# A change to a kernel

A Trainium2 kernel in Tile. Each change is traced through the code before it is run; then its result is given, and at the end why.

## The inputs

From the reference program:

~~~python
D_MODEL = 1024
BATCH = 1
SEQ = 1024
DEPTH = 2
N_MIXERS = 2
N_ATTN_LAYERS = (DEPTH + 1) // 2
N_SGU_LAYERS = DEPTH // 2
N_HEADS = 16
N_KV_HEADS = 4
HEAD_DIM = 64
Q_PER_KV = N_HEADS // N_KV_HEADS
WINDOW = 128
BLOCK = 128
Q_DIM = N_HEADS * HEAD_DIM
KV_DIM = N_KV_HEADS * HEAD_DIM
QKV_DIM = Q_DIM + 2 * KV_DIM
ALIBI_MAX_BIAS = 8.0
CHUNK = 128
SGU_HALF = 3 * D_MODEL
N_SGU_GROUPS = 8
SGU_GROUP_DIM = SGU_HALF // N_SGU_GROUPS
D_FF = 2816
CONV_WIDTH = 3
EPS = 1e-6
kernel_name = "hybrid_swa_sgu_convffn_trunk"
_drawn_inputs = setup_inputs
def setup_inputs(seed: int = 0) -> dict:
    key = jax.random.key(seed)
    ks = jax.random.split(key, 24)
    f32 = jnp.float32
    def nrm(k, shape, scale):
        return jax.random.normal(k, shape, f32) * scale
    nA, nB = N_ATTN_LAYERS, N_SGU_LAYERS
    return {
        "x": nrm(ks[0], (BATCH, SEQ, D_MODEL), 1.0),
        "attn_w_qkv": nrm(ks[1], (nA, D_MODEL, QKV_DIM), D_MODEL ** -0.5),
        "attn_b_qkv": nrm(ks[2], (nA, QKV_DIM), 0.02),
        "attn_sinks": nrm(ks[3], (nA, N_HEADS), 1.0),
        "attn_w_o": nrm(ks[4], (nA, Q_DIM, D_MODEL), Q_DIM ** -0.5),
        "attn_b_o": nrm(ks[5], (nA, D_MODEL), 0.02),
        "sgu_w_in": nrm(ks[6], (nB, D_MODEL, 2 * SGU_HALF), D_MODEL ** -0.5),
        "sgu_ln_g": 1.0 + nrm(ks[7], (nB, SGU_HALF), 0.05),
        "sgu_ln_b": nrm(ks[8], (nB, SGU_HALF), 0.02),
        "sgu_w_s": nrm(ks[9], (nB, N_SGU_GROUPS, CHUNK, CHUNK), CHUNK ** -0.5),
        "sgu_b_s": 1.0 + nrm(ks[10], (nB, N_SGU_GROUPS, CHUNK), 0.05),
        "sgu_w_out": nrm(ks[11], (nB, SGU_HALF, D_MODEL), SGU_HALF ** -0.5),
        "ffn_w_in": nrm(ks[12], (DEPTH, D_MODEL, 2 * D_FF), D_MODEL ** -0.5),
        "ffn_conv_w": nrm(ks[13], (DEPTH, CONV_WIDTH, D_FF), CONV_WIDTH ** -0.5),
        "ffn_conv_b": nrm(ks[14], (DEPTH, D_FF), 0.02),
        "ffn_w_out": nrm(ks[15], (DEPTH, D_FF, D_MODEL), D_FF ** -0.5),
        "norm_mix_pre": 1.0 + nrm(ks[16], (DEPTH, D_MODEL), 0.05),
        "norm_mix_post": 1.0 + nrm(ks[17], (DEPTH, D_MODEL), 0.05),
        "norm_ffn_pre": 1.0 + nrm(ks[18], (DEPTH, D_MODEL), 0.05),
        "norm_ffn_post": 1.0 + nrm(ks[19], (DEPTH, D_MODEL), 0.05),
    }
def setup_inputs(seed=0):
    import zlib
    import numpy as np
    out = dict(_drawn_inputs(seed))
    spreads = {}
    factors = {'sgu_ln_g': 3.713, 'sgu_ln_b': 21.816, 'ffn_conv_b': 3.548, 'sgu_b_s': 4.823}
    for name, (base, spread) in spreads.items():
        noise = np.random.default_rng([zlib.crc32(name.encode()), seed]).standard_normal(out[name].shape)
        drawn = base * np.exp(spread * noise) if base else spread * noise
        out[name] = __import__('jax').numpy.asarray(drawn.astype(out[name].dtype))
    for name, factor in factors.items():
        out[name] = (out[name] * factor).astype(out[name].dtype)
    return out
~~~

## The kernel

This version passes the check below. Parts that the changes do not touch are left out, as marked.

~~~python
from collections import deque
from contextlib import ExitStack
import concourse.bass as bass
import concourse.tile as tile
from concourse import mybir
from concourse.masks import make_identity
from concourse._compat import with_exitstack
F32 = mybir.dt.float32
F32R = mybir.dt.float32r
AF = mybir.ActivationFunctionType
ALU = mybir.AluOpType
P = 128
D = 1024
S = 1024
KC = D // P
NT = S // P
HALF = 512
NHEAD = 16
QD = 1024
KVD = 256
HD = 64
SGH = 3072
NG = 8
DFF = 2816
EPS = 1e-6
NEG = -1.0e30
GRP = 2
PLAIN_FFN = 1
PLAIN_V = 2
V = lambda nc: nc.vector
G = lambda nc: nc.gpsimd
EN = dict(t1=V, t2=V, t3=G, t4=G)
LOP = 3
@with_exitstack
def trunk_kernel(
    ctx: ExitStack,
    tc: tile.TileContext,
    x, w_qkv, b_qkv, sinks, w_o, b_o,
    sw_in, ln_g, ln_b, w_s, b_s, sw_out,
    fw_in, conv_w, conv_b, fw_out,
    n_mix_pre, n_mix_post, n_ffn_pre, n_ffn_post,
    out,
):
# ... lines 44 to 46 left out
    const = ctx.enter_context(tc.tile_pool(name="const", bufs=1))
    hp = ctx.enter_context(tc.tile_pool(name="hp", bufs=1))
    accp = ctx.enter_context(tc.tile_pool(name="accp", bufs=NT))
    rawp = ctx.enter_context(tc.tile_pool(name="rawp", bufs=2))
    wp = ctx.enter_context(tc.tile_pool(name="wp", bufs=8))
    tap = ctx.enter_context(tc.tile_pool(name="tap", bufs=8))
    work = ctx.enter_context(tc.tile_pool(name="work", bufs=3))
    xnp = ctx.enter_context(tc.tile_pool(name="xnp", bufs=4))
    gainp = ctx.enter_context(tc.tile_pool(name="gainp", bufs=1))
    tiny = ctx.enter_context(tc.tile_pool(name="tiny", bufs=4))
    dram = ctx.enter_context(tc.tile_pool(name="dram", bufs=1, space=bass.MemoryType.DRAM))
    psum = ctx.enter_context(tc.tile_pool(name="psum", bufs=4, space=bass.MemoryType.PSUM))
    pso = ctx.enter_context(tc.tile_pool(name="pso", bufs=2, space=bass.MemoryType.PSUM))
    pst = ctx.enter_context(tc.tile_pool(name="pst", bufs=2, space=bass.MemoryType.PSUM))
    def mm_bank():
        return psum.tile([P, HALF], F32, name="mm", tag="mm")
    def out_bank():
        return pso.tile([P, HALF], F32, name="ob", tag="ob")
    def tr_bank():
        return pst.tile([P, HALF], F32, name="tb", tag="tb")
    ident = const.tile([P, P], F32, name="ident")
    make_identity(nc, ident)
    mhalf = const.tile([P, NT], F32, name="mhalf")
    nc.gpsimd.memset(mhalf, -0.5)
    def columns(name, rows):
        stage = work.tile([P, D], F32, name="stage", tag="work")
        n = 0
        for r in rows:
            dst = stage[n:n + r.shape[0], :P]
            if len(r.shape) == 3:
                dst = dst.rearrange("r (i d) -> r i d", i=r.shape[1])
            nc.sync.dma_start(out=dst, in_=r)
            n += r.shape[0]
        t = mm_bank()
        nc.tensor.transpose(out=t[:, :n], in_=stage[:n, :P], identity=ident[:n, :n])
        sb = const.tile([P, n], F32, name=name)
        nc.scalar.copy(out=sb, in_=t[:, :n])
        return sb
    cws, lncols = [], []
    def bcast(name, row, n, pool):
        t = pool.tile([P, n], F32, name=name, tag=name)
        nc.sync.dma_start(out=t, in_=row.partition_broadcast(P))
        return t
    lo_turn = [0]
    def unit(src_aps, shape):
        raw = rawp.tile(shape, F32, name="raw", tag="raw")
        for sl, src in src_aps:
            nc.sync.dma_start(out=raw[sl], in_=src)
        hi = wp.tile(shape, F32R, name="whi", tag="w")
        lo = wp.tile(shape, F32R, name="wlo", tag="w")
        nc.scalar.copy(out=hi, in_=raw)
        lo_turn[0] += 1
        eng = nc.gpsimd if lo_turn[0] % LOP == 0 else nc.vector
        eng.tensor_tensor(out=lo, in0=raw, in1=hi.bitcast(F32), op=ALU.subtract)
        return hi, lo
    ALLS = (slice(None),)
    def in_unit(w, col):
        return unit([(ALLS, w[:, col:col + P].rearrange("(c p) n -> p c n", p=P))], [P, KC, P])
    def out_unit(src_aps):
        return unit(src_aps, [P, D])
    def passes(hi, lo, mhi, mlo):
        return ((hi, mhi), (hi, mlo), (lo, mhi))
    def in_proj(wu, h, half, parts=1):
        ps = mm_bank()
        m = HALF // parts
        for i in range(parts):
            cs = slice(i * m, (i + 1) * m)
            n = 0
            for k in range(KC):
                for a, b in passes(*wu, *h[half]):
                    nc.tensor.matmul(ps[:, cs], a[:, k, :], b[:, k, cs], start=n == 0, stop=n == 3 * KC - 1)
                    n += 1
        return ps
    def half_of(i):
        return slice(i * HALF, (i + 1) * HALF)
    def tok(t):
        return slice(t * P, (t + 1) * P)
    def split_act(pool, src, half_cols):
        hi = pool.tile([P, half_cols], F32R, name="ahi", tag="act")
        lo = pool.tile([P, half_cols], F32R, name="alo", tag="act")
        nc.scalar.copy(out=hi, in_=src)
        nc.vector.tensor_tensor(out=lo, in0=src, in1=hi.bitcast(F32), op=ALU.subtract)
        return hi, lo
    def rstd_of(ss, scale, n=1):
        r = tiny.tile([P, n], F32, name="rstd", tag="rstd")
        nc.gpsimd.tensor_scalar(out=r, in0=ss, scalar1=scale, scalar2=EPS, op0=ALU.mult, op1=ALU.add)
        nc.gpsimd.tensor_tensor(out=r, in0=r, in1=mhalf[:, :n], op=ALU.pow)
        return r
    def rms(src, junk):
        ss = tiny.tile([P, 1], F32, name="ss", tag="ss")
        if len(junk.shape) == 3:
            src = src.rearrange("p (k q) -> p k q", q=P)
        nc.scalar.activation(junk, src, AF.Square, accum_out=ss)
        return rstd_of(ss, 1.0 / D)
    def new_half(i):
        return (hp.tile([P, KC, HALF], F32R, name=f"hhi{i}", tag=f"hhi{i}"),
                hp.tile([P, KC, HALF], F32R, name=f"hlo{i}", tag=f"hlo{i}"))
    deferred = deque()
    def poke(keep=0):
        if len(deferred) > keep:
            deferred.popleft()()
    def flush(keep=0):
        while len(deferred) > keep:
            poke(keep)
    def new_xn():
        flush(3)
        return xnp.tile([P, D], F32, name="xn", tag="xn")
    def h_slots(h, t):
        if len(h) == t // 4:
            h.append(new_half(t // 4))
        return [a[:, :, tok(t % 4)] for a in h[t // 4]]
    def pre_norm(xt, xn, g, h, t):
        hhi, hlo = h_slots(h, t)
        r = rms(xt, hlo)
        nc.vector.scalar_tensor_tensor(out=xn, in0=xt, scalar=r, in1=g, op0=ALU.mult, op1=ALU.mult)
        def transposes():
            for q in range(2):
                tp = tr_bank().rearrange("p (k q) -> p k q", q=P)
                ks = slice(4 * q, 4 * q + 4)
                for k in range(4):
                    nc.tensor.transpose(out=tp[:, k, :], in_=xn[:, tok(4 * q + k)], identity=ident)
                nc.scalar.copy(out=hhi[:, ks], in_=tp)
                nc.vector.tensor_tensor(out=hlo[:, ks], in0=tp, in1=hhi.bitcast(F32)[:, ks], op=ALU.subtract)
        deferred.append(transposes)
    class Sub:
        def __init__(self, x_src, x_dst, g_post, g_pre, bias=None):
            self.x_src, self.x_dst = x_src, x_dst
            self.acc = [None] * NT
            self.bias = bias
            self.gpost = bcast("gpost", g_post, D, gainp)
            self.gpre = None if g_pre is None else bcast("gpre", g_pre, D, gainp)
            self.h = []
            self.banks = 0
        def bank(self):
            self.banks += 1
            return out_bank() if self.bias is not None or self.banks % 3 == 0 else mm_bank()
        def xtile(self, t):
            if self.gpre is not None:
                xt = work.tile([P, D], F32, name="xt", tag="work")
            else:
                if t % 4 == 0:
                    self.xh = [hp.tile([P, 2, D], F32, name="xh", tag=tag) for tag in
                               (("hhi0", "hlo0") if t == 0 else ("hhi1", "hlo1"))]
                xt = self.xh[t // 2 % 2][:, t % 2, :]
            nc.sync.dma_start(out=xt, in_=self.x_src[tok(t), :])
            return xt
        def add(self, chunks, t, last):
            first = self.acc[t] is None
            final = self.gpre is None
            if last:
                xt, y = self.xtile(t), new_xn()
                junk = new_xn() if final else h_slots(self.h, t)[0]
                ss = tiny.tile([P, 2], F32, name="ss2", tag="ss2")
            if first:
                self.acc[t] = accp.tile([P, D], F32, name="acc", tag="acc")
# ... lines 202 to 222 left out
            if last:
                ms = tiny.tile([P, 2], F32, name="ms", tag="ms")
# ... lines 225 to 228 left out
                r = tiny.tile([P, 1], F32, name="rstd", tag="rstd")
                nc.gpsimd.tensor_tensor(out=r, in0=ms[:, 1:2], in1=mhalf[:, :1], op=ALU.pow)
                for cs in ([half_of(0), half_of(1)] if final else [slice(0, D)]):
                    nc.vector.scalar_tensor_tensor(out=xt[:, cs], in0=y[:, cs], scalar=r, in1=xt[:, cs],
                                                   op0=ALU.mult, op1=ALU.add)
                    nc.sync.dma_start(out=self.x_dst[tok(t), cs], in_=xt[:, cs])
                if not final:
                    pre_norm(xt, y, self.gpre, self.h, t)
    def attention(x_src, x_dst, g_in, g_post, g_pre):
        with tc.tile_pool(name="attn", bufs=1) as ap, tc.tile_pool(name="attn2", bufs=2) as ap2, \
                tc.tile_pool(name="aact", bufs=4) as aact:
            h = []
            xts = []
            def load_x(t):
                xt = accp.tile([P, D], F32, name="x0", tag="acc")
                nc.sync.dma_start(out=xt, in_=x_src[tok(t), :])
                xts.append(xt)
            load_x(0)
            gin = bcast("gpre", g_in, D, gainp)
            load_x(1)
            pre_norm(xts[0], new_xn(), gin, h, 0)
            wv = [unit([(ALLS, w_qkv[0, half_of(kk), QD + KVD:].rearrange("(c p) n -> p c n", p=P))],
                       [P, 4, KVD]) for kk in range(2)]
            pre_norm(xts[1], new_xn(), gin, h, 1)
            vb = work.tile([P, D], F32, name="vb", tag="work")[:, :KVD]
            nc.sync.dma_start(out=vb, in_=b_qkv[0, QD + KVD:].partition_broadcast(P))
            qrow = b_qkv[0, 0:QD].rearrange("(p i r d) -> p r i d", p=2, i=2, r=4)
            cols = columns("att_cols", [b_qkv[0, QD:QD + KVD].rearrange("(c d) -> c d", d=P)] +
                           [qrow[p] for p in range(2)])
            kb = ap.tile([P, 2], F32, name="kb")
            nc.vector.tensor_scalar(out=kb, in0=cols[:, 0:2], scalar1=HD ** -0.5, scalar2=None, op0=ALU.mult)
            sk = bcast("sk", sinks[0], NHEAD, ap)
            dist = ap.tile([P, 2 * P], F32, name="dist")
            nc.gpsimd.iota(dist, pattern=[[-1, 2 * P]], base=P, channel_multiplier=1,
                           allow_small_or_imprecise_dtypes=True)
            nc.gpsimd.affine_select(out=dist, in_=dist, compare_op=ALU.is_ge, fill=-NEG, base=P,
                                    pattern=[[-1, 2 * P]], channel_multiplier=1)
            nc.gpsimd.affine_select(out=dist, in_=dist, compare_op=ALU.is_ge, fill=-NEG, base=-1,
                                    pattern=[[1, 2 * P]], channel_multiplier=-1)
            vt2 = [tap.tile([P, 4, KVD], F32, name="vt", tag="ta") for _ in range(2)]
            vt = [vt2[t // 4][:, t % 4, :] for t in range(NT)]
            def v_proj(t):
                ps = mm_bank()
                hhi, hlo = h[t // 4]
                sl = tok(t % 4)
                n = 0
                for k in range(KC):
                    for a, b in passes(hhi, hlo, *wv[k // 4]):
                        nc.tensor.matmul(ps[:, :KVD], a[:, k, sl], b[:, k % 4, :], start=n == 0, stop=n == 23)
                        n += 1
                nc.vector.tensor_tensor(out=vt[t], in0=ps[:, :KVD], in1=vb, op=ALU.add)
            kz = [[tap.tile([P, 2, HALF], F32R, name="kz", tag="ta") for _ in range(2)] for _ in range(2)]
            for halves in kz:
                for z in halves:
                    for i in range(2):
                        nc.gpsimd.memset(z.bitcast(F32)[(1 - i) * HD:(2 - i) * HD, i, :], 0.0)
            ku, qu, qt = {}, {}, {}
            qs = [tap.tile([P, 2, HALF], F32R, name="qt", tag="ta") for _ in range(2)]
            def heads(c):
                return 8 * (c // 4) + c % 4, 8 * (c // 4) + 4 + c % 4
            def k_proj(p, half):
                if half == 0:
                    ku[p] = in_unit(w_qkv[0], QD + p * P)
                ps = in_proj(ku[p], h, half)
                kt = ap.tile([P, HALF], F32, name="kt")
                nc.scalar.activation(kt, ps, AF.Identity, bias=kb[:, p:p + 1], scale=HD ** -0.5)
                khi, klo = kz[half]
                for i in range(2):
                    rows = slice(i * HD, (i + 1) * HD)
                    nc.scalar.copy(out=khi[rows, i, :], in_=kt[rows])
                    nc.vector.tensor_tensor(out=klo[rows, i, :], in0=kt[rows], in1=khi.bitcast(F32)[rows, i, :],
                                            op=ALU.subtract)
            def q_proj(c, half):
                if half == 0:
                    qu[c] = unit([((slice(None), slice(None), slice(i * HD, (i + 1) * HD)),
                                   w_qkv[0, :, hd * HD:(hd + 1) * HD].rearrange("(c p) n -> p c n", p=P))
                                  for i, hd in enumerate(heads(c))], [P, KC, P])
                ps = in_proj(qu[c], h, half)
                qhi, qlo = qs[half][:, 0, :], qs[half][:, 1, :]
                nc.scalar.activation(qhi, ps, AF.Identity, bias=cols[:, 2 + c:3 + c])
                nc.vector.scalar_tensor_tensor(out=qlo, in0=ps, scalar=cols[:, 2 + c:3 + c], in1=qhi.bitcast(F32),
                                               op0=ALU.add, op1=ALU.subtract)
                qt[c, half] = qhi, qlo
            def keys0(b, n):
                return P if 2 * b + n == 0 else 0
            bias, kept = {}, {}
            def scores(c, b):
                p, r = c // 4, c % 4
                if b == 0:
                    bias[c] = ap2.tile([P, 2, 2 * P], F32, name="bias")
                    for i in range(2):
                        nc.vector.tensor_scalar(out=bias[c][:, i, :], in0=dist,
                                                scalar1=-(2.0 ** (-8.0 * (heads(c)[i] + 1) / NHEAD)),
                                                scalar2=None, op0=ALU.mult)
                sp = [tr_bank().rearrange("p (i k) -> p i k", i=2) for _ in range(2)]
                for n in range(2):
                    t = 2 * b + n
                    blocks = [kb for kb in (t - 1, t) if kb >= 0]
                    runs = [[kb] for kb in blocks] if t == 4 else [blocks]
                    for run in runs:
                        k0 = (run[0] - t + 1) * P
                        out_cols = sp[n][:, :, k0:k0 + P * len(run)]
                        key_cols = slice(run[0] % 4 * P, run[0] % 4 * P + P * len(run))
                        ms = passes(*qt[c, b // 2], *kz[run[0] // 4])
                        for m, (q, k) in enumerate(ms):
                            nc.tensor.matmul(out_cols, q[:, tok(t % 4)], k[:, :, key_cols],
                                             start=m == 0, stop=m == len(ms) - 1)
                pr = xnp.tile([P, D], F32, name="pr", tag="xn").rearrange("p (i n k) -> p i n k", i=2, n=2)
                mx = tiny.tile([P, 2, 2], F32, name="mx", tag="mx")
                for i in range(2):
                    for n in range(2):
                        k0 = keys0(b, n)
                        nc.vector.tensor_tensor_reduce(
                            out=pr[:, i, n, k0:], in0=sp[n][:, i, k0:], in1=bias[c][:, i, k0:],
                            op0=ALU.add, op1=ALU.max, scale=1.0, scalar=NEG, accum_out=mx[:, i, n:n + 1])
                skb = sk[:, 8 * p + r:8 * p + r + 5:4].unsqueeze(2).broadcast_to([P, 2, 2])
                nm = tiny.tile([P, 2, 2], F32, name="nm", tag="nm")
                nc.vector.tensor_tensor(out=mx, in0=mx, in1=skb, op=ALU.max)
                nc.vector.tensor_scalar(out=nm, in0=mx, scalar1=-1.0, scalar2=None, op0=ALU.mult)
                es = tiny.tile([P, 2, 2], F32, name="es", tag="es")
                nc.vector.tensor_tensor(out=es, in0=skb, in1=mx, op=ALU.subtract)
                den = tiny.tile([P, 2, 2], F32, name="den", tag="den")
                nc.scalar.activation(es, es, AF.Exp)
                for i in range(2):
                    for n in range(2):
                        k0 = keys0(b, n)
                        nc.scalar.activation(pr[:, i, n, k0:], pr[:, i, n, k0:], AF.Exp,
                                             bias=nm[:, i, n:n + 1], accum_out=den[:, i, n:n + 1])
                nc.vector.tensor_tensor(out=den, in0=den, in1=es, op=ALU.add)
                nc.vector.reciprocal(out=den, in_=den)
                for i in range(2):
                    for n in range(2):
                        k0 = keys0(b, n)
                        nc.vector.tensor_scalar(out=pr[:, i, n, k0:], in0=pr[:, i, n, k0:],
                                                scalar1=den[:, i, n:n + 1], scalar2=None, op0=ALU.mult)
                return pr
            def values(c, b, pr):
                p = c // 4
                pt = work.tile([P, D], F32, name="pt", tag="work").rearrange("p (n k i q) -> p n k i q", n=2, k=2, i=2)
# ... lines 368 to 375 left out
                for n in range(2):
                    k0 = keys0(b, n) // P
                    for kb in range(k0, 2):
                        nc.tensor.matmul(po[:, n], vt[2 * b + n - 1 + kb][:, p * P:(p + 1) * P],
                                         pt[:, n, kb], start=kb == k0, stop=kb == 1)
                if c % 2 == 0:
                    if b == 0:
                        kept[c] = [wp.tile([P, NT, P], F32R, name="akept", tag="w") for _ in range(2)]
                    ahi, alo = (a[:, 2 * b:2 * b + 2, :] for a in kept[c])
                else:
                    ahi = aact.tile([P, 2, P], F32R, name="ahi", tag="act")
                    alo = aact.tile([P, 2, P], F32R, name="alo", tag="act")
                for i in range(2):
                    rows = slice(i * HD, (i + 1) * HD)
                    nc.scalar.copy(out=ahi[rows], in_=po[rows, :, i, :])
                    nc.vector.tensor_tensor(out=alo[rows], in0=po[rows, :, i, :], in1=ahi.bitcast(F32)[rows],
                                            op=ALU.subtract)
                return ahi, alo
            for t in range(2, NT):
                load_x(t)
            for t in range(NT):
                if t + 2 < NT:
                    pre_norm(xts[t + 2], new_xn(), gin, h, t + 2)
                poke()
                v_proj(t)
                if t % 4 == 3:
                    k_proj(0, t // 4)
                    q_proj(0, t // 4)
            cws.extend(columns(f"cw{i}", [conv_w[i].rearrange("k (c d) -> (k c) d", d=P),
                                          conv_b[i].rearrange("(c d) -> c d", d=P)]) for i in range(2))
            lncols.append(columns("lncol", [v[0].rearrange("(c d) -> c d", d=P) for v in (ln_g, ln_b)]))
            sub = Sub(x_src, x_dst, g_post, g_pre, bias=b_o[0])
            items = [(c, b) for c in range(8) for b in range(NT // 2)]
            probs, acts, wo = {}, {}, {}
            LAG = 1
            for i in range(len(items) + LAG + 1):
                if i < len(items):
                    c, b = items[i]
                    probs[i] = scores(c, b)
                    if c == 3 and b >= 2:
                        k_proj(1, b - 2)
                    if c < 7 and b % 2 == 1:
                        q_proj(c + 1, b // 2)
                j = i - LAG
                if 0 <= j < len(items):
                    acts[j] = values(*items[j], probs.pop(j))
                j -= 1
                if 0 <= j < len(items):
                    c, b = items[j]
                    if b == 0:
                        wo[c] = out_unit([((slice(n * HD, (n + 1) * HD),), w_o[0, hd * HD:(hd + 1) * HD, :])
                                          for n, hd in enumerate(heads(c))])
                    ahi, alo = acts.pop(j)
                    if c % 2 == 0:
                        continue
# ... lines 431 to 437 left out
    H4 = KC // 2
    def sub_(out, a, b, eng=None):
        (eng or nc.vector).tensor_tensor(out=out, in0=a, in1=b, op=ALU.subtract)
    def add_(out, a, b, eng=None):
        (eng or nc.vector).tensor_tensor(out=out, in0=a, in1=b, op=ALU.add)
    class Blocks:
        def __init__(self, h):
            self.h = h
            self.t = {}
        def steps(self):
            (h0, l0), (h1, l1) = self.h
            def f(t):
                return t.bitcast(F32)
            for name, pool, tag in (("T2", tap, "ta"), ("T1", tap, "ta"), ("T3", accp, "acc"), ("T4", accp, "acc")):
                self.t[name] = [[pool.tile([P, 2, HALF], F32R, name=name, tag=tag) for _ in range(2)]
                                for _ in range(2)]
            def split(name, q, t):
                hi, lo = (x[q] for x in self.t[name])
                nc.scalar.copy(out=hi, in_=t)
                sub_(lo, t, f(hi), EN.get('l'+name[1], V)(nc))
            def temp():
                return work.tile([P, 2, HALF], F32, name="tsum", tag="work")
            for q in range(2):
                ka, kb = slice(2 * q, 2 * q + 2), slice(H4 + 2 * q, H4 + 2 * q + 2)
                t3 = temp()
                sub_(t3, f(h1)[:, kb], f(h1)[:, ka], EN['t3'](nc))
                add_(t3, t3, f(l1)[:, kb], EN['t3'](nc))
                sub_(t3, t3, f(l1)[:, ka], EN['t3'](nc))
                yield
                t1 = temp()
                sub_(t1, f(h1)[:, ka], f(h0)[:, ka], EN['t1'](nc))
                add_(t1, t1, f(l1)[:, ka], EN['t1'](nc))
                yield
                sub_(t1, t1, f(l0)[:, ka], EN['t1'](nc))
                yield
                t2 = temp()
                sub_(t2, f(h1)[:, kb], t1, EN['t2'](nc))
                yield
                add_(t2, t2, f(l1)[:, kb], EN['t2'](nc))
                split("T2", q, t2)
                split("T1", q, t1)
                yield
                split("T3", q, t3)
                yield
                t4 = temp()
                sub_(t4, f(h0)[:, kb], t2, EN['t4'](nc))
                yield
                add_(t4, t4, f(l0)[:, kb], EN['t4'](nc))
                split("T4", q, t4)
                yield
        def __getitem__(self, name):
            if name in self.t:
                hi, lo = self.t[name]
                return lambda k: (hi[k // 2][:, k % 2, :], lo[k // 2][:, k % 2, :])
            half, k0 = {"B11": (0, 0), "B21": (0, H4), "B12": (1, 0), "B22": (1, H4)}[name]
            hi, lo = self.h[half]
            return lambda k: (hi[:, k0 + k, :], lo[:, k0 + k, :])
    TERMS = (("A11", "B11"), ("S2", "T2"), ("A12", "B21"), ("S1", "T1"), ("S3", "T3"), ("S4", "B22"), ("A22", "T4"))
    def weight_sums(a11, a12, a21, a22, s1, s2, s3, s4, split):
        first = split(a11)
        add_(s1, a21, a22)
        sub_(s2, s1, a11)
        out = [first, split(s2), split(a12), split(s1)]
        sub_(s3, a11, a21)
        out.append(split(s3))
        sub_(s4, a12, s2)
        out.append(split(s4))
        out.append(split(a22))
        return out
    def split_eng():
        lo_turn[0] += 1
        return nc.gpsimd if lo_turn[0] % LOP == 0 else nc.vector
    def pair_unit(w, c0, c1):
        raws = []
        for col in (c0, c1):
            raw = rawp.tile([P, KC, P], F32, name="raw", tag="raw")
            nc.sync.dma_start(out=raw, in_=w[:, col:col + P].rearrange("(c p) n -> p c n", p=P))
            raws.append(raw)
        sa = xnp.tile([P, 2, H4, P], F32, name="sums", tag="xn")
        sb = xnp.tile([P, 2, H4, P], F32, name="sums", tag="xn")
        def split(src):
            t = wp.tile([P, 2, H4, P], F32R, name="wsum", tag="w")
            nc.scalar.copy(out=t[:, 0], in_=src)
            sub_(t[:, 1], src, t.bitcast(F32)[:, 0], split_eng())
            return t
        return weight_sums(raws[0][:, :H4], raws[0][:, H4:], raws[1][:, :H4], raws[1][:, H4:],
                           sa[:, 0], sa[:, 1], sb[:, 0], sb[:, 1], split)
# ... lines 525 to 527 left out
        nc.scalar.copy(out=p1, in_=a)
# ... lines 529 to 547 left out
    def pair_chain(ws, blocks, out):
        def product(wsum, name):
            def go(bank, first):
                n = 0
                for k in range(H4):
                    for x, y in passes(wsum[:, 0, k, :], wsum[:, 1, k, :], *blocks[name](k)):
                        nc.tensor.matmul(bank, x, y, start=first and n == 0, stop=n == 3 * H4 - 1,
                                         skip_group_check=True)
                        n += 1
            return go
        pu = gainp.tile([P, 2, HALF], F32, name="pu", tag="gpost")
        u2 = gainp.tile([P, 2, HALF], F32, name="u2", tag="gpre")[:, 0]
        a, b, c = out_bank(), mm_bank(), mm_bank()
        yield from chain([product(w, t[1]) for w, t in zip(ws, TERMS)], pu[:, 0], u2, pu[:, 1], a, b, c, out)
    def out_phase(nchunk, ad, w_out, make_sub):
        sub = make_sub()
        groups = [range(j, min(j + GRP, nchunk)) for j in range(0, nchunk, GRP)]
        def chunk(j, tiles=None):
            res = []
            for n, src in enumerate((ad[j], w_out[tok(j), :])):
                raw = rawp.tile([P, D], F32, name="raw", tag="raw")
                nc.sync.dma_start(out=raw, in_=src)
                if tiles is None:
                    pool, tag = ((tap, "ta"), (wp, "w"))[n]
                    hi, lo = (pool.tile([P, D], F32R, name="ohl", tag=tag) for _ in range(2))
# ... lines 573 to 578 left out
        def tile_(units, t, last):
            sub.add([(ahi[:, tok(t)], alo[:, tok(t)], whi, wlo) for ahi, alo, whi, wlo in units], t, last)
# ... lines 581 to 585 left out
        for g, group in enumerate(groups[-3:]):
            if g == 0:
                spare = [hp.tile([P, 4, D], F32R, name="spare", tag=tag) for tag in ("hhi1", "hlo1")]
# ... lines 589 to 597 left out
        return sub.h
    def run(gen, *background):
        for _ in gen:
            poke()
            for b in background:
                next(b, None)
    def ffn(layer, h, make_sub):
        nfc = DFF // P
        ad = dram.tile([nfc, P, S], F32, name=f"ad{layer}")
        cw = cws[layer]
        gu, uu, gs = {}, {}, {}
        def tap_w(k, j):
            return cw[:, k * nfc + j:k * nfc + j + 1]
        def new_gs(j):
            gs[j] = gsp.tile([P, 2 + S], F32, name="gs")
            nc.gpsimd.memset(gs[j][:, 0:2], 0.0)
        def conv(j, cv, t0, n):
            nc.scalar.activation(cv, gs[j][:, 2 + t0:2 + t0 + n], AF.Copy, scale=tap_w(2, j))
            for k in (1, 0):
                nc.vector.scalar_tensor_tensor(out=cv, in0=gs[j][:, k + t0:k + t0 + n], scalar=tap_w(k, j),
                                               in1=cv, op0=ALU.mult, op1=ALU.add)
            nc.scalar.activation(cv, cv, AF.Gelu_apprx_tanh, bias=tap_w(3, j))
        with tc.tile_pool(name="gsp", bufs=2) as gsp, tc.tile_pool(name="cvp", bufs=3) as cvp:
            def part(j, half, parts):
# ... lines 622 to 628 left out
                cv = cvp.tile([P, HALF], F32, name="cv")
# ... lines 630 to 645 left out
            for j in range(2 * PLAIN_FFN, nfc, 2):
                cv = {}
                def g_out(i, jj, ps, rest):
                    dst = gs[j + i][:, 2 + jj * HALF:2 + (jj + 1) * HALF]
                    if rest is None:
                        nc.scalar.copy(out=dst, in_=ps)
                    else:
                        add_(dst, ps, rest)
                    if i != jj:
                        cv[i] = work.tile([P, S], F32, name="cv", tag="work")
                        conv(j + i, cv[i], 0, S)
                def u_out(i, jj, ps, rest):
                    dst = cv[i][:, half_of(jj)]
                    if rest is not None:
                        add_(rest, ps, rest)
                        ps = rest
                    nc.vector.tensor_tensor(out=dst, in0=ps, in1=dst, op=ALU.mult)
                    if i != jj:
                        nc.sync.dma_start(out=ad[j + i], in_=cv[i])
                gw = pair_unit(fw_in[layer], j * P, (j + 1) * P)
                new_gs(j)
                new_gs(j + 1)
                run(pair_chain(gw, blocks, g_out))
                uw = pair_unit(fw_in[layer], DFF + j * P, DFF + (j + 1) * P)
                run(pair_chain(uw, blocks, u_out))
        return out_phase(nfc, ad, fw_out[layer], make_sub)
    def sgu(h, make_sub):
        nb = SGH // HALF
        nj = SGH // P
        vd = dram.tile([S, SGH], F32, name="vd")
        ad = dram.tile([nj, P, S], F32, name="ads")
        mv = const.tile([P, NT, 2], F32, name="mv")
        rv = const.tile([P, NT], F32, name="rv")
        NQ = HALF // 2
        with tc.tile_pool(name="vsp", bufs=2) as vsp, tc.tile_pool(name="vst", bufs=1) as vst:
            st = vst.tile([P, NT, 2 * nb, 6], F32, name="st")
            blocks = None
            for n in range(PLAIN_V):
                wu = []
                for k2 in range(KC // 2):
                    wu.append(unit([(ALLS, sw_in[0, 2 * k2 * P:(2 * k2 + 2) * P, SGH + n * HALF:SGH + (n + 1) * HALF]
                                     .rearrange("(c p) n -> p c n", p=P))], [P, 2, HALF]))
                    if n:
                        if k2 == 0:
                            banks = [mm_bank() for _ in range(4)] + [out_bank() for _ in range(2)] + \
                                [tr_bank() for _ in range(2)]
                        v_part(h, wu[-1], banks, k2, range(NT))
                        for _ in range(6):
                            next(bs, None)
# ... lines 695 to 706 left out
                for t in range(NT):
                    vs = vsp.tile([P, HALF], F32, name="vs")
# ... lines 709 to 713 left out
            def raw_block(n, i, k, pool, tag):
                t = pool.tile([P, H4, NQ], F32, name="rawv", tag=tag)
                c = SGH + n * HALF + i * NQ
                nc.sync.dma_start(out=t, in_=sw_in[0, half_of(k), c:c + NQ].rearrange("(c p) n -> p c n", p=P))
                return t
            def split(src):
                hi = wp.tile([P, H4, NQ], F32R, name="vhi", tag="w")
                lo = wp.tile([P, H4, NQ], F32R, name="vlo", tag="w")
                nc.scalar.copy(out=hi, in_=src)
                sub_(lo, src, hi.bitcast(F32), split_eng())
                return hi, lo
            for n in range(PLAIN_V, nb):
# ... lines 726 to 729 left out
                sums = [work.tile([P, H4, NQ], F32, name="sums", tag="work") for _ in range(4)]
                ws = weight_sums(a11, a12, a21, a22, *sums, split)
                def product(w, name):
                    def go(bank, first):
                        for r in range(2):
                            for q in range(2):
                                m = 0
                                for k in range(H4):
                                    bh, bl = (x[:, tok(2 * r + q)] for x in blocks[name](k))
                                    for x, y in passes(bh, bl, w[0][:, k, :], w[1][:, k, :]):
                                        nc.tensor.matmul(bank[r][:, q * NQ:(q + 1) * NQ], x, y,
                                                         start=first and q == 0 and m == 0, stop=m == 3 * H4 - 1,
                                                         skip_group_check=True)
                                        m += 1
                    return go
                def v_out(r, i, jj, ps, rest):
                    if rest is None:
                        rest = vsp.tile([P, HALF], F32, name="vs")
# ... lines 748 to 761 left out
                p1 = vsp.tile([P, 2, HALF], F32, name="p1")
                u2 = gainp.tile([P, 2, HALF], F32, name="u2", tag="gpost")
                u4 = gainp.tile([P, 2, HALF], F32, name="u4", tag="gpre")
                go = [product(w, t[1]) for w, t in zip(ws, TERMS)]
                def each(f):
                    for r in range(2):
                        f(r)
# ... lines 769 to 786 left out
        with tc.tile_pool(name="sgu", bufs=1) as sp, tc.tile_pool(name="wsp", bufs=2) as wsp, \
                tc.tile_pool(name="vnp", bufs=3) as vnp, tc.tile_pool(name="sgp", bufs=3) as sgp:
            lncol = lncols[0]
            ones = sp.tile([P, P], F32, name="ones")
            nc.gpsimd.memset(ones, 1.0)
            def group_weights(g):
                bs = wsp.tile([P, P], F32, name="bs")
                nc.sync.dma_start(out=bs, in_=b_s[0, g].partition_broadcast(P))
                ws = wsp.tile([P, P], F32, name="ws")
# ... lines 796 to 800 left out
                wst = wsp.tile([P, P], F32, name="wst")
# ... lines 802 to 804 left out
                rs = wsp.tile([P, P], F32, name="rs")
# ... lines 806 to 808 left out
            def need(j):
                for g in range(j // 3, (min(j + 1, nj - 1)) // 3 + 1):
                    if g not in gws:
                        gws[g] = group_weights(g)
            def needs(j):
                yield
                need(j)
                yield
            need(0)
            for j in range(0, nj, 2):
                ws = pair_unit(sw_in[0], j * P, (j + 1) * P)
                ut = {}
                for i in range(2):
                    wst, rs, bs = gws[(j + i) // 3]
                    tb[i] = sgp.tile([P, P], F32, name="tb")
                    nc.vector.scalar_tensor_tensor(out=tb[i], in0=rs, scalar=lncol[:, nj + j + i:nj + j + i + 1],
                                                   in1=bs, op0=ALU.mult, op1=ALU.add)
                def v_norm(i, jj):
                    vn = vnp.tile([P, 4, P], F32, name="vn")
                    nc.sync.dma_start(out=vn, in_=vd[half_of(jj), tok(j + i)].rearrange("(t p) d -> p t d", p=P))
                    for t in range(4):
                        tt = 4 * jj + t
                        nc.gpsimd.tensor_scalar(out=vn[:, t, :], in0=vn[:, t, :], scalar1=mv[:, tt, 0:1],
                                                scalar2=rv[:, tt:tt + 1], op0=ALU.subtract, op1=ALU.mult)
                    return vn
                def u_out(i, jj, ps, rest):
                    if i not in ut:
                        ut[i] = work.tile([P, S], F32, name="ut", tag="work")
# ... lines 837 to 853 left out
    def v_part(h, wu, banks, k2, tiles):
        for t in tiles:
            hhi, hlo = h[t // 4]
            for kk in range(2):
                k = 2 * k2 + kk
                for m, (a, b) in enumerate(passes(hhi, hlo, *wu)):
                    nc.tensor.matmul(banks[t], a[:, k, tok(t % 4)], b[:, kk, :], start=k == 0 and m == 0,
                                     stop=k == KC - 1 and m == 2)
    xs = [dram.tile([S, D], F32, name=f"xs{i}") for i in range(3)]
# ... lines 863 to 866 left out
_INS = ["x", "attn_w_qkv", "attn_b_qkv", "attn_sinks", "attn_w_o", "attn_b_o",
# ... lines 868 to 870 left out
_OUT = (1, S, D)
def kernel(**inputs):
# ... lines 873 to 877 left out
    for name in _INS:
        a = _np.ascontiguousarray(inputs[name])
        arrays[f"in_{name}"] = a
        args.append(nc.dram_tensor(f"in_{name}", a.shape, mybir.dt.from_np(a.dtype), kind="ExternalInput").ap())
    args.append(nc.dram_tensor("out_x", _OUT, F32, kind="ExternalOutput").ap())
# ... lines 883 to 887 left out
~~~

## The check

Each version is built for the chip and then run in the instruction-level simulator with its race detector on. The run must end, and the outputs must be finite and agree with the reference within bounds. A version can fail by a data race, a semaphore race, a deadlock, NaN or inf, wrong values, a read of memory that it has not written, or a refusal by the build. The simulator fills memory that was never written with NaN and refuses most reads of bytes that still belong to an earlier tile. Tile gives a tile its slot at its first write; tiles of one tag take their slots in the order in which the code first writes them, while other ready work may be reordered; a deadlock over slots is found when the kernel is built.

## Change 1, to the kernel above

~~~diff
--- before.py
+++ after.py
@@ -31,6 +31,7 @@
 G = lambda nc: nc.gpsimd
 EN = dict(t1=V, t2=V, t3=G, t4=G)
 LOP = 3
+FT = ([0, 1, 2, 3, 4], [5], [6, 7])
 @with_exitstack
 def trunk_kernel(
     ctx: ExitStack,
@@ -277,13 +278,11 @@
                         nc.tensor.matmul(ps[:, :KVD], a[:, k, sl], b[:, k % 4, :], start=n == 0, stop=n == 23)
                         n += 1
                 nc.vector.tensor_tensor(out=vt[t], in0=ps[:, :KVD], in1=vb, op=ALU.add)
-            kz = [[tap.tile([P, 2, HALF], F32R, name="kz", tag="ta") for _ in range(2)] for _ in range(2)]
-            for halves in kz:
-                for z in halves:
-                    for i in range(2):
-                        nc.gpsimd.memset(z.bitcast(F32)[(1 - i) * HD:(2 - i) * HD, i, :], 0.0)
-            ku, qu, qt = {}, {}, {}
+            keys = [[tap.tile([P, S], F32R, name="keys", tag="ta") for _ in range(2)] for _ in range(2)]
+            ku, qu = {}, {}
             qs = [tap.tile([P, 2, HALF], F32R, name="qt", tag="ta") for _ in range(2)]
+            def side(i):
+                return slice(i * HD, (i + 1) * HD)
             def heads(c):
                 return 8 * (c // 4) + c % 4, 8 * (c // 4) + 4 + c % 4
             def k_proj(p, half):
@@ -292,23 +291,30 @@
                 ps = in_proj(ku[p], h, half)
                 kt = ap.tile([P, HALF], F32, name="kt")
                 nc.scalar.activation(kt, ps, AF.Identity, bias=kb[:, p:p + 1], scale=HD ** -0.5)
-                khi, klo = kz[half]
+                cs = half_of(half)
                 for i in range(2):
-                    rows = slice(i * HD, (i + 1) * HD)
-                    nc.scalar.copy(out=khi[rows, i, :], in_=kt[rows])
-                    nc.vector.tensor_tensor(out=klo[rows, i, :], in0=kt[rows], in1=khi.bitcast(F32)[rows, i, :],
+                    own, other = side(i), side(1 - i)
+                    khi, klo = keys[i]
+                    nc.scalar.copy(out=khi[own, cs], in_=kt[own])
+                    nc.vector.tensor_tensor(out=klo[own, cs], in0=kt[own], in1=khi.bitcast(F32)[own, cs],
                                             op=ALU.subtract)
+                    for z in keys[i]:
+                        z = z.bitcast(F32)
+                        nc.sync.dma_start(out=z[other, cs], in_=z[own, cs])
             def q_proj(c, half):
                 if half == 0:
                     qu[c] = unit([((slice(None), slice(None), slice(i * HD, (i + 1) * HD)),
                                    w_qkv[0, :, hd * HD:(hd + 1) * HD].rearrange("(c p) n -> p c n", p=P))
                                   for i, hd in enumerate(heads(c))], [P, KC, P])
                 ps = in_proj(qu[c], h, half)
-                qhi, qlo = qs[half][:, 0, :], qs[half][:, 1, :]
-                nc.scalar.activation(qhi, ps, AF.Identity, bias=cols[:, 2 + c:3 + c])
-                nc.vector.scalar_tensor_tensor(out=qlo, in0=ps, scalar=cols[:, 2 + c:3 + c], in1=qhi.bitcast(F32),
-                                               op0=ALU.add, op1=ALU.subtract)
-                qt[c, half] = qhi, qlo
+                lo = ap2.tile([P, HALF], F32R, name="qlo")
+                for i in range(2):
+                    own, other = side(i), side(1 - i)
+                    q = qs[half][:, i, :]
+                    nc.scalar.activation(q[own], ps[own], AF.Identity, bias=cols[own, 2 + c:3 + c])
+                    nc.vector.scalar_tensor_tensor(out=lo[own], in0=ps[own], scalar=cols[own, 2 + c:3 + c],
+                                                   in1=q.bitcast(F32)[own], op0=ALU.add, op1=ALU.subtract)
+                    nc.sync.dma_start(out=q.bitcast(F32)[other], in_=lo.bitcast(F32)[own])
             def keys0(b, n):
                 return P if 2 * b + n == 0 else 0
             bias, kept = {}, {}
@@ -323,23 +329,18 @@
                 sp = [tr_bank().rearrange("p (i k) -> p i k", i=2) for _ in range(2)]
                 for n in range(2):
                     t = 2 * b + n
-                    blocks = [kb for kb in (t - 1, t) if kb >= 0]
-                    runs = [[kb] for kb in blocks] if t == 4 else [blocks]
-                    for run in runs:
-                        k0 = (run[0] - t + 1) * P
-                        out_cols = sp[n][:, :, k0:k0 + P * len(run)]
-                        key_cols = slice(run[0] % 4 * P, run[0] % 4 * P + P * len(run))
-                        ms = passes(*qt[c, b // 2], *kz[run[0] // 4])
-                        for m, (q, k) in enumerate(ms):
-                            nc.tensor.matmul(out_cols, q[:, tok(t % 4)], k[:, :, key_cols],
-                                             start=m == 0, stop=m == len(ms) - 1)
+                    seen = slice(max(t - 1, 0) * P, (max(t - 1, 0) + 2) * P)
+                    for i in range(2):
+                        for m, k in enumerate(keys[i]):
+                            nc.tensor.matmul(sp[n][:, i, :], qs[b // 2][:, i, tok(t % 4)], k[:, seen],
+                                             start=m == 0, stop=m == 1)
                 pr = xnp.tile([P, D], F32, name="pr", tag="xn").rearrange("p (i n k) -> p i n k", i=2, n=2)
                 mx = tiny.tile([P, 2, 2], F32, name="mx", tag="mx")
                 for i in range(2):
                     for n in range(2):
                         k0 = keys0(b, n)
                         nc.vector.tensor_tensor_reduce(
-                            out=pr[:, i, n, k0:], in0=sp[n][:, i, k0:], in1=bias[c][:, i, k0:],
+                            out=pr[:, i, n, k0:], in0=sp[n][:, i, :2 * P - k0], in1=bias[c][:, i, k0:],
                             op0=ALU.add, op1=ALU.max, scale=1.0, scalar=NEG, accum_out=mx[:, i, n:n + 1])
                 skb = sk[:, 8 * p + r:8 * p + r + 5:4].unsqueeze(2).broadcast_to([P, 2, 2])
                 nm = tiny.tile([P, 2, 2], F32, name="nm", tag="nm")
@@ -393,7 +394,7 @@
                 return ahi, alo
             for t in range(2, NT):
                 load_x(t)
-            for t in range(NT):
+            def token_tile(t):
                 if t + 2 < NT:
                     pre_norm(xts[t + 2], new_xn(), gin, h, t + 2)
                 poke()
@@ -401,6 +402,9 @@
                 if t % 4 == 3:
                     k_proj(0, t // 4)
                     q_proj(0, t // 4)
+            first_tiles = FT
+            for t in first_tiles[0]:
+                token_tile(t)
             cws.extend(columns(f"cw{i}", [conv_w[i].rearrange("k (c d) -> (k c) d", d=P),
                                           conv_b[i].rearrange("(c d) -> c d", d=P)]) for i in range(2))
             lncols.append(columns("lncol", [v[0].rearrange("(c d) -> c d", d=P) for v in (ln_g, ln_b)]))
@@ -411,6 +415,9 @@
             for i in range(len(items) + LAG + 1):
                 if i < len(items):
                     c, b = items[i]
+                    if 0 < i < len(first_tiles):
+                        for t in first_tiles[i]:
+                            token_tile(t)
                     probs[i] = scores(c, b)
                     if c == 3 and b >= 2:
                         k_proj(1, b - 2)
~~~

### Trace

1. Hunks in order.
   - `FT` splits the eight token tiles into three groups.
   - `kz` (4 tiles, tag "ta") becomes `keys`, 4 tiles `[P, S]`, same tag. The memsets go, and `side` is added.
   - `k_proj` writes `own` rows by ScalarE and VectorE, and fills `other` rows by DMA.
   - `q_proj` gets a new tile `qlo` in `ap2` (bufs=2, 2 KiB each) and fills `qs` by halves, one by DMA.
   - `scores` makes two matmuls per (n, i) into `sp[n][:, i, :]`, and the `in0` index of the reduce changes.
   - The token loop becomes `token_tile`. Tiles 0 to 4 run before `columns`/`Sub`, tile 5 inside trip i=1, and tiles 6 and 7 inside trip i=2. This touches tags "xn", "w", "mm", "work" and "gpre".

2. Is the new contraction right? `q[own]` holds the rounded q and `q[other]` holds `lo[own]`. `khi` holds the same rounded key in both row halves, and `klo` likewise. Over 128 partitions, the first matmul gives qhi·khi + qlo·khi and the second gives qhi·klo + qlo·klo. That is the old three terms plus a tiny fourth. The values agree.

3. Block indices.
   - t=0: `seen` is columns 0:256. The wanted block 0 lands in bank columns 0:128, and `in0=sp[n][:, i, :2 * P - k0]` with k0=128 reads exactly those, against `bias[c][:, i, 128:]`.
   - t=4: `seen` is 384:640, which crosses both halves of one `keys` tile.
   - t=7: `seen` is 768:1024. All lie inside S=1024.

   Every column read must be written. For i=0 and i=1, t reaches 3, so half 0 suffices, and it comes from token 3 (`if t % 4 == 3`). For i=2, half 1 comes from token 7, run just before `scores`. This closes.

4. PSUM: i=0 starts and stops in a bank, then i=1 starts in the same bank. The Trainium skill's PSUM page says a first matmul clears written bits over the bank but leaves data. Group i=0 is already stopped, so its 256 columns stay readable.

5. Operands: `ps[own]`, `cols[own]` and `q[own]` all start at partition 0 or 64 together, so the two SBUF inputs of the VectorE instruction share a quadrant. The DMAs move SBUF to SBUF at equal dtype through `bitcast(F32)`, with disjoint source and destination rows. Legal by the printed lines.

6. Overwrites of `keys` for p=1: `k_proj(1, 0)` follows `scores(3, 2)`, which reads block 3 last. `scores(3, 3)` reads blocks 5 to 7 (half 1), rewritten only afterwards by `k_proj(1, 1)`. No lost key.

7. Space, in bytes. Shared pools: hp 65536, accp 32768, rawp 8192, wp 32768, tap 32768, work 12288, xnp 16384, gainp 8192, together 208896. Printed const is about 1600 and printed tiny about 1024, giving 211520. Attention now: ap 3168, ap2 4096+4096, aact 4096, giving 15456, total 226976. The passing SGU phase takes at least 2304+4096+8192=14592, total 226112. The peak rises by 864 bytes, still below 229376 (224 KiB). The usual 208 KiB figure was already exceeded by passing code, so it is not the builder's bound here. No refusal follows from these numbers.

8. Does `Sub` collide with `gin`? Both use tag "gpre" with bufs=1, and `Sub` is built before `token_tile(5)`, whose `pre_norm(xts[7], ..., gin, ...)` still reads `gin`. The new `gpre` load must wait for that read. The read needs `xts[7]`, an "xn" slot and `rstd`, none of which needs the new `gpre`, whose first printed use is in `pre_norm` at the end of `Sub.add`. A delay, not a cycle.

9. Tag "xn" (4 slots): after token 4 the deferred transposes are 5 and 6. `pr` of item 0 takes a third slot and xn of tile 7 the fourth. `poke` in token 5 then runs transposes 5 and frees a slot for `pr` of item 1. Fits. Tag "work" (3 slots): `vb` now lives to token 7, leaving two slots for `stage` and `pt`, each freed in turn. Fits from a free pool.

10. Tag "w" (`bufs=8`), counted tile by tile. `wv` is two calls of `unit`, each giving hi and lo: 4 slots, read by every `v_proj` up to `v_proj(7)`. Token 3 calls `k_proj(0, 0)`, where `ku[p] = in_unit(...)` takes 2, and `q_proj(0, 0)`, where `qu[c] = unit(...)` takes 2. Total 8 of 8. `ku[0]` is last read by `k_proj(0, 1)` and `qu[0]` by `q_proj(0, 1)`, both in token 7. So none of the eight is released before token tile 7's projections.

11. Who asks for a ninth? Trip i=1: `items[1]` is (0, 1). Token 5 runs, then `scores(0, 1)`, then `if c < 7 and b % 2 == 1: q_proj(c + 1, b // 2)`, that is `q_proj(1, 0)`. With `half == 0` it makes `qu[1]`, two new "w" tiles. Tokens 6 and 7 come only in trip i=2. Before the change all token tiles preceded item 0, so all eight slots were on their way to release by then.

12. Could the build simply run tokens 6 and 7 first? `q_proj(1, 0)` takes `ps = mm_bank()` in `in_proj`, whose first matmul reads `qu[1]`. `v_proj(6)`, `v_proj(7)`, `k_proj(0, 1)` and `q_proj(0, 1)` each take an `mm_bank()` too, later in the code. Tiles of tag "mm" are first written in code order, so those four cannot be first written until the bank of `q_proj(1, 0)` is. That bank needs `qu[1]`; `qu[1]` needs a "w" slot; a "w" slot needs `v_proj(7)`, `k_proj(0, 1)` or `q_proj(0, 1)`. The circle is closed. Four "mm" buffers do not help, because the order, not the count, binds.

13. Does an early release break the circle? `passes(hhi, hlo, *wv[k // 4])` runs k over 0..7, so `v_proj(7)` reads both `wv` units. `kept[0]` of `values(0, 0)` also asks for two "w" tiles in trip i=1, after `qu[1]`, adding to the demand. No line frees a slot.

14. Weighing: values, indices, PSUM groups and operands hold, and the space total has a margin. The slot cycle between "w" and "mm" arises on every schedule that keeps first-write order within a tag, and is met when the kernel is built, before any simulated access. The forecast is a deadlock over slots, at `q_proj(1, 0)` in trip i=1.

Verdict before the run: it deadlocks (chance of passing: 6 in 100).

### Result

The version deadlocked.

~~~text
DeadlockException: Deadlock detected!
Tile bias_1381 (needed by I-1382, InstTensorScalarPtr from kernel.py::326) is waiting for a slot of tag 'bias' (without tag= or offset=, a tile's tag is its name) of pool 'attn2' (bufs=2); all of that tag's slots are held by bias_1005, bias_533.
Tile raw_1096 (needed by I-1097, InstDMACopy from kernel.py::95) is waiting for a slot of tag 'raw' (without tag= or offset=, a tile's tag is its name) of pool 'rawp' (bufs=2); all of that tag's slots are held by raw_649, raw_911.
Tile whi_652 (needed by I-654, InstTensorCopy from kernel.py::98) is waiting for a slot of tag 'w' of pool 'wp' (bufs=8); all of that tag's slots are held by whi_132, whi_138, whi_383, whi_425, wlo_133, wlo_139, wlo_384, wlo_426.
If the tiles on a line above must be live at the same time, raise bufs= for their tag or give some of them another tag.
  line 890, in kernel: with tile.TileContext(nc, schedule_with_timeline_sim=True) as tc:
~~~

## Trying a fix

Steps 10 to 12 found this. The message's `whi_652` is `qu[1]`'s hi tile, and the eight holders are `wv`, `ku[0]` and `qu[0]`. Tiles 6 and 7 must precede `q_proj(1, 0)`. `FT` is the place: `kept[0]` also wants "w" tiles in trip 1.

~~~diff
--- before.py
+++ after.py
@@ -32,5 +32,5 @@
 EN = dict(t1=V, t2=V, t3=G, t4=G)
 LOP = 3
-FT = ([0, 1, 2, 3, 4], [5], [6, 7])
+FT = ([0, 1, 2, 3, 4], [5, 6, 7])
 @with_exitstack
 def trunk_kernel(
~~~

Token tile 7 now precedes `q_proj(1, 0)` and `kept[0]`, so all eight "w" holders have their last readers earlier in the code. Item 0 still precedes tiles 5 to 7. Tag "xn" holds tiles 5, 6, `pr` and 7, exactly four, and `poke` then frees tiles 5, 6 and 7. The first "mm" and "tb" uses depend on nothing later. The risks left are the 864 bytes of extra space and a fault hidden behind the deadlock, such as the SBUF to SBUF copies. Chance of passing: 83 in 100.

The patched version passed the check.

The pass confirms that the slot cycle is gone and that the pools fit, including those of the left-out lines. The new contraction and its SBUF to SBUF copies now ran within bounds, in the simulator and not on a chip. The patch cures the fault: `qu[1]` asks after the last reads of the holders. It gives up `scores(0, 1)` ahead of tiles 6 and 7; item 0 still precedes tiles 5 to 7.

## Why change 1 failed

The deciding rule is the stated slot order: tiles of one tag are first written in the order of the code. A request for a full tag must therefore not stand ahead of the reads that free it, when those reads need a first write of another tag that comes, in the code, after a first write of that tag which itself needs the requested tile. Here the other tag is "mm"; the message does not name it, so that link rests on the rule.

Before the change the loop over all of `range(NT)` ended before item 0, so no request for `qu[1]` could stand ahead of token 7's reads.

On a chip. The build stops while the instructions are being ordered, so no program exists and nothing reaches a chip.

The trace in hindsight. The forecast was right, by the right cause; steps 10 to 12 decided it. The message confirms that eight "w" slots were held while a ninth tile waited.

Recounted: 208896, 211520, 226976, 226112 and the difference of 864 all hold for the printed tiles, as do the deferred transposes 5 and 6 after token 4. Step 7 is too firm in one sentence: 226112 is a floor for the SGU phase, so by the printed tiles the peak rises by at most 864 bytes, and left-out lines could change either total.

The patched version settles what the deadlock had hidden. It changes only `FT`, so the pools of step 7 fit as they stand, and the contraction and `seen` indices of steps 2 and 3 gave outputs within bounds.

To carry over. When a loop that holds the last reads of slot-limited tiles is split and its tail moved behind later work, count the tag's slots at each new request in code order, and check whether the releasing reads now need a tile of another tag whose first write must follow one that needs the waiting tile.
